# A change to a kernel

A Trainium2 kernel in raw Bass. Each change is traced through the code before it is run; then its result is given, and at the end why.

## The inputs

From the reference program:

~~~python
D_MODEL = 1024
BATCH = 1
SEQ = 512
DEPTH = 1
RWKV_HEADS = 8
RWKV_HEAD = 64
RWKV_WIDTH = RWKV_HEADS * RWKV_HEAD
DECAY_LORA = 64
AAA_LORA = 64
GATE_LORA = 128
RWKV_COLS = 3 * RWKV_WIDTH + DECAY_LORA + AAA_LORA + GATE_LORA
RWKV_SPLITS = [RWKV_WIDTH, 2 * RWKV_WIDTH, 3 * RWKV_WIDTH,
               3 * RWKV_WIDTH + DECAY_LORA, 3 * RWKV_WIDTH + DECAY_LORA + AAA_LORA]
DECAY_SCALE = 0.606531
LN_X_EPS = 64e-5
ATT_HEADS = 8
ATT_HEAD = 64
ATT_WIDTH = ATT_HEADS * ATT_HEAD
ATT_COLS = 3 * ATT_WIDTH
MOBA_BLOCK = 256
MOBA_TOPK = 3
Q_BLOCK = 128
ROPE_THETA = 10000.0
GATE_COLS = 2 * D_MODEL
IN_COLS = RWKV_COLS + ATT_COLS + GATE_COLS
N_GROUPS = 4
EXPERTS_PER_GROUP = 8
N_EXPERTS = N_GROUPS * EXPERTS_PER_GROUP
EXPERT_TOPK = 2
D_EXPERT = D_MODEL // 2
NORM_EPS = 1e-6
NEG_INF = -1e30
kernel_name = 'hybrid_rwkv7_moba_hmoe'
~~~

The reference program's inputs, by name, type and shape:

~~~text
x: float32 [1, 512, 1024]
c: float32 [1, 1024]
w_ada: float32 [1, 1024, 6144]
b_ada: float32 [1, 6144]
ln1_g: float32 [1, 1024]
ln2_g: float32 [1, 1024]
w_in: float32 [1, 1024, 5376]
mu_shift: float32 [1, 1792]
w0: float32 [1, 512]
w_lora_up: float32 [1, 64, 512]
a0: float32 [1, 512]
a_lora_up: float32 [1, 64, 512]
g_lora_up: float32 [1, 128, 512]
k_k: float32 [1, 512]
k_a: float32 [1, 512]
r_k: float32 [1, 8, 64]
lnx_g: float32 [1, 512]
lnx_b: float32 [1, 512]
q_norm_g: float32 [1, 64]
k_norm_g: float32 [1, 64]
w_br_rwkv: float32 [1, 512, 1024]
w_br_moba: float32 [1, 512, 1024]
w_out: float32 [1, 1024, 1024]
w_rg: float32 [1, 1024, 4]
b_rg: float32 [1, 4]
w_re: float32 [1, 1024, 32]
b_re: float32 [1, 32]
w1: float32 [1, 32, 1024, 512]
w3: float32 [1, 32, 1024, 512]
w2: float32 [1, 32, 512, 1024]
~~~

## The kernel

This version passes the check below. Parts that the changes do not touch are left out, as marked.

~~~python
import numpy as np
import concourse.bass as bass
from concourse import mybir
from contextlib import ExitStack
P = 128
SEQ, D = 512, 1024
TT = SEQ // P
KT = D // P
HD = 64
HEADS = 8
W = HEADS * HD
CT = W // P
# ... lines 13 to 24 left out
def shape_constants():
# ... lines 26 to 52 left out
    parts["first_wins"] = np.broadcast_to(NEXP - np.arange(NEXP), (P, NEXP))
    parts["pass_starts"] = np.broadcast_to(SLOTS * np.arange(1, SEQ // SLOTS), (P, SEQ // SLOTS - 1))
    token = i[:, None, None, None] + P * np.arange(TT)[None, None, :, None]
    parts["token_next"] = np.broadcast_to(1 + token, (P, 2, TT, 1)).reshape(P, 2 * TT)
    parts["centre"] = eye - same / HD
    at, cols = {}, 0
    for k, v in parts.items():
        at[k] = (cols, v.shape[1])
        cols += v.shape[1]
    return np.ascontiguousarray(np.concatenate([np.asarray(v, np.float32) for v in parts.values()], 1)), at
CONSTS, CONST_AT = shape_constants()
VECS = [("mu_shift", 14)] + [(n, CT) for n in ("w0", "a0", "k_k", "k_a", "r_k", "lnx_g", "lnx_b")] + [("b_ada", 2 * KT), ("ln1_g", KT), ("c", KT)]
VEC_AT = {n: (sum(k for _, k in VECS[:i]), k) for i, (n, k) in enumerate(VECS)}
VEC_COLS = sum(k for _, k in VECS)
def hybrid_layer(nc, A, out):
    f32, f32r, i32, u32, bf16 = mybir.dt.float32, mybir.dt.float32r, mybir.dt.int32, mybir.dt.uint32, mybir.dt.bfloat16
    ALU, ACT, AX = mybir.AluOpType, mybir.ActivationFunctionType, mybir.AxisListType
    IOA = bass.IndirectOffsetOnAxis
    ctx = ExitStack()
    with ctx:
        def sem(name):
            return ctx.enter_context(nc.semaphore(name))
# ... lines 75 to 92 stand in the diff
        bank = [banks[i // 2][:, i % 2, :] for i in range(8)]
        def const(name, parts=P):
            at, n = CONST_AT[name]
            return consts[0:parts, at:at + n]
        ident = const("ident")
        first = ExitStack()
        sb = pool_of(first)
        ring = sb("ring", [P, NRING, KT, 512])
        hT = sb("hT", [P, KT, SEQ])
        zr = sb("zr", [P, 14, SEQ])
        ahat = sb("ahat", [P, CT, SEQ])
        bhat = sb("bhat", [P, CT, SEQ])
        qkv = sb("qkv", [P, TT, 3 * W])
        tokm = sb("tokm", [P, TT, CT, 4, P])
        cols = sb("cols", [P, VEC_COLS + 14 + 4 + 16])
        small = sb("small", [P, 64])
        eps_x, eps2 = small[:, 60:61], small[:, 58:59]
        vec = {n: cols[:, at:at + k] for n, (at, k) in VEC_AT.items()}
        mu, bias1, ln1, c_col = vec["mu_shift"], vec["b_ada"], vec["ln1_g"], vec["c"]
        mu1 = cols[:, VEC_COLS:VEC_COLS + 14]
        col = dict(vec, k_a1=cols[:, VEC_COLS + 14:VEC_COLS + 18])
# ... lines 114 to 119 stand in the diff
        ADA_ORDER = [0, 2, 1, 3]
        ada_turn = ADA_ORDER.index
        def ada_rows_of(n):
            t, i = ((2, 2), (2, 3), (3, 2), (3, 1))[ada_turn(n)]
            return tokm[:, t, i, :, :].rearrange("p a b -> p (a b)")
        row_heads = small[:, 56:57]
        warm = hT[:, 0, 0:P]
        xp = [ring[:, 2, i, :] for i in range(8)]
        xs = [mod[:, i, :] for i in range(8)]
        lora_wa = tokm[:, 3, 3, :, :].rearrange("p a b -> p (a b)")
        decay_end = sb("decay_end", [P, CT, NCH])
        decay_end2 = sb("decay_end2", [P, TT, HEADS])
        flat = ring[:, :, :, :].rearrange("p s k n -> p (s k n)")
        def group_part(k, at, n, heads=4):
            return flat[:, 3072 * k + at:3072 * k + at + n].rearrange("p (h n) -> p h n", h=heads)
        NG = 4
        FORMS = [flat[:, 3072 * k:3072 * k + 1024].rearrange("p (f h n) -> p f h n", f=4, h=4) for k in range(NG)]
        INV, INVT = ([group_part(k, at, 256) for k in range(NG)] for at in (1024, 1280))
        PP, XX, WU, HH = ([group_part(k, at, n) for k in range(NG)] for at, n in ((1536, 256), (1792, 256), (2048, 512), (2560, 256)))
        GG, QQ = PP, INV
        HH_OF = [flat[:, 6144 * i:6144 * i + 6144].rearrange("p (g n) -> p g n", g=2)[:, :, 2560:2816] for i in range(2)]
        STATE = xs[0].rearrange("p (h n) -> p h n", h=HEADS)
        DECAYS = mod[:, 1:5, :].rearrange("p a n -> p (a n)").rearrange("p (s h n) -> p s h n", s=TT, h=HEADS)
# ... lines 143 to 163 left out
        w_ring = keep("w_ring", [P, 5, KT * DE])
        picked = keep("picked", [P, 2, D])
        xT = keep("xT", [P, KT, 2 * SLOTS])
        w_ab = keep("w_ab", [P, KT * DE])
        w_qkv = keep("w_qkv", [P, KT * DE])
        silu_a, hid = (keep(n, [SLOTS, DE]) for n in ("silu_a", "hid"))
        hidT = keep("hidT", [P, 4, SLOTS])
        slot_rows = keep("slot_rows", [SLOTS, NPASS], i32)
        row_weight = keep("row_weight", [SLOTS, NPASS])
        now = keep("now", [P, 2], i32)
        passes = keep("passes", [1, 1 + MAXOV], i32)
        pair_slots = keep("pair_slots", [P, NEXP // 2], i32)
        keep("w_pad", [P, 600 + NPASS - NEXP // 2])
        w_tok = keep("w_tok", [P, 2, KT * DE])
        W1_IN = [w_ab[:, :], w_tok[:, 1, :], w_ring[:, 4, :]]
        W3_IN = [w_tok[:, 0, :], w_ring[:, 1, :], w_qkv[:, :]]
        W2_IN = [w_ring[:, 2, :], w_ring[:, 3, :], w_ring[:, 0, :]]
        w13_view = lambda flat: flat.rearrange("p (k n) -> p k n", k=KT)
        w2_view = lambda flat: flat.rearrange("p (k n) -> p k n", k=4)
        h2 = W3_IN[2].rearrange("p (t n) -> p t n", t=TT)
        first_w1 = (ada_buf[:, :, :].rearrange("p k n -> p (k n)"), mod[:, 4:6, :].rearrange("p k n -> p (k n)"))
        ys = mod[0:SLOTS, 2:6, :].rearrange("p (b a) n -> p b (a n)", b=2)
        rt_at = CONST_AT["causal2"][0]
# ... lines 187 to 192 stand in the diff
            xT_flat[:, 0:512], xT_flat[:, 512:1024], rt[:, 1024:1536], qkv.rearrange("p t n -> p (t n)")[:, 4096:4608])]
        h2T = lambda t, k: h2T_low[:, k, P * t:P * t + P] if k < 4 else h2T_high[t][:, k - 4, :]
        w_route, b_route = rt[:, 0:KT * NR].rearrange("p (k n) -> p k n", n=NR), rt[:, 288:288 + NR]
        L = rt[:, 324:324 + TT * NR].rearrange("p (t n) -> p t n", n=NR)
        stats = [rt[:, 468 + 4 * i:472 + 4 * i] for i in range(20)]
        ln_stat = rt[:, 548:564]
        square_sc = rt[:, 1408:1920]
        h2t_bank = lambda t, n: bank[((2, 3), (1, 4))[t % 2][n]]
        gsel, gtmp = (rt[:, 564 + 16 * i:580 + 16 * i].rearrange("p (t n) -> p t n", n=GROUPS) for i in range(2))
        counts, over, over_to, over_from = (rt[:, 596 + 32 * i:628 + 32 * i] for i in range(4))
        ones32 = rt[:, 724:756]
        spare = rt[:, 996:997]
        steps = rt[:, 772:772 + NEXP * (SEQ // SLOTS - 1)].rearrange("p (n s) -> p n s", s=SEQ // SLOTS - 1)
        pass_tmp = rt[0:1, 756:772]
        values = rt[:, 1024:1024 + 2 * TT * 2 * NEXP].rearrange("p (k t c n) -> p (k t) c n", k=2, t=TT, c=2)
        slot_hot = rt2[:, 512:1024].rearrange("p (j s) -> p j s", s=SLOTS)
        empty = rt[0:SLOTS, 1024 + 512:1024 + 512 + NEXP]
        pair_empty = rt[:, 1568:1568 + NEXP // 2]
        token_row, token_hot_over = rt[:, 0:512], rt[0:SLOTS, 1024:1536]
        all_ones, over_token, pair_token = rt[:, 1024:1536], rt[0:SLOTS, 1864:1864 + MAXOV], rt[:, 1880:1880 + NEXP // 2]
        pair_rows = mod[:, 2:4, :].rearrange("p a n -> p (a n)")
        rows_hi, rows_lo = pairs_r[:, 0:1024], pairs_r[:, 1024:2048]
        pair_hot = [pairs_r[:, 2048 + 512 * i:2560 + 512 * i] for i in range(2)]
        LE, CAND, _, _, PICKS = (rt2[:, 128 * i:128 * i + 128].rearrange("p (t n) -> p t n", n=NEXP) for i in range(5))
# ... lines 217 to 222 left out
        s_bias2, ada_used, s_ada2 = sem("s_bias2"), sem("ada_used"), sem("s_ada2")
        ring_in = [sem(f"ring_in{i}") for i in range(NRING + 5)]
        ada_ld = [sem(f"ada_ld{i}") for i in range(NADA // 2)] + ring_in[5:8]
        ada_in, ada_mm, ada_out = sem("ada_in"), sem("ada_mm"), sem("ada_out")
# ... lines 227 to 237 left out
        qk_mm, qk_a = sem("qk_mm"), sem("qk_a")
        s_mm, max_v, exp_a = sem("s_mm"), sem("max_v"), sem("exp_a")
        gn_done, rsum_v = sem("gn_done"), sem("rsum_v")
        cut_a, cut_v = sem("cut_a"), sem("cut_v")
        pt_mm, pt_a, pv_mm, pv_out = sem("pt_mm"), sem("pt_a"), sem("pv_mm"), sem("pv_out")
        s_ln2, s_route_w, ssq2, var2, h2_v = (sem(n) for n in (
            "s_ln2", "s_route_w", "ssq2", "var2", "h2_v"))
        h2_stored, h2t_mm, h2t_a, logit_mm, picks_v, rank_mm = (sem(n) for n in (
            "h2_stored", "h2t_mm", "h2t_a", "logit_mm", "picks_v", "rank_mm"))
        exp_in, exp_out, fresh_v, slots_v, slots_mm, gather_v = (sem(n) for n in (
            "exp_in", "exp_out", "fresh_v", "slots_v", "slots_mm", "gather_v"))
        s_first_w1 = sem("s_first_w1")
        out_count = lambda j: j + 1 + (1 if j >= TT + 2 else 0)
        w1_in, w3_in, w2_in = ([sem(f"{n}_in{c}") for c in range(NSLOT)] for n in ("w1", "w3", "w2"))
        rows_in, xt_mm, xt_a = [sem(f"rows_in{b}") for b in range(2)], sem("xt_mm"), sem("xt_a")
        up_mm, silu_done, hid_v, ht_mm, ht_a, w2_mm = (sem(n) for n in (
            "up_mm", "silu_done", "hid_v", "ht_mm", "ht_a", "w2_mm"))
        y_v, rows_cut_a, rows_cut_v, prod_mm, prod_v = sem("y_v"), sem("rows_cut_a"), sem("rows_cut_v"), sem("prod_mm"), sem("prod_v")
        ov_now, ov_ready, ov_in, ov_rows, ov_xt, ov_xe = (sem(n) for n in (
            "ov_now", "ov_ready", "ov_in", "ov_rows", "ov_xt", "ov_xe"))
        ov_mm, ov_half, ov_hid, ov_ht, ov_hte, ov_y, ov_ys, ov_out = (sem(n) for n in (
            "ov_mm", "ov_half", "ov_hid", "ov_ht", "ov_hte", "ov_y", "ov_ys", "ov_out"))
# ... lines 260 to 265 stand in the diff
        bonus_in, forms_done = sem("bonus_in"), sem("forms_done")
        turn_mm, turn_a, prep_done = sem("turn_mm"), sem("turn_a"), sem("prep_done")
        solve_mm, solve_v, solve_a = ([sem(f"{n}{k}") for k in range(NG)] for n in ("solve_mm", "solve_v", "solve_a"))
        w13_in = (solve_mm, solve_v, solve_a)
        w2_part = ((w1_in[0], w1_in[2]), (w1_in[1], w3_in[0], w3_in[1], w3_in[2]))
        IN_PARTS = (*range(NSLOT, NSLOT + 4), *range(NEXP - 4, NEXP))
        whole_before = lambda e: sum(i % NSLOT == e % NSLOT and i not in IN_PARTS for i in range(min(e, NEXP)))
        parts_count = lambda e: sum(16 if i == NSLOT else 32 for i in IN_PARTS if i <= e and i % NSLOT == e % NSLOT)
        w1_count = lambda e: 16 * whole_before(e) + (16 if e % NSLOT == 2 else 0)
        w3_count = lambda e: 16 * whole_before(e) + (16 if e % NSLOT else 0)
        W2_PART_BASE = tuple(tuple((w1_count if s is w1_in[c] else w3_count)(NEXP // NSLOT * NSLOT + NSLOT + c) for s in row for c in range(NSLOT) if s in (w1_in[c], w3_in[c])) for row in w2_part)
        chain_mm, chain_v, s_de2, out_y, out_a = sem("chain_mm"), sem("chain_v"), sem("s_de2"), sem("out_y"), sem("out_a")
        gn_mm, gn_v, gn_a = sem("gn_mm"), sem("gn_v"), sem("gn_a")
        w_ada = A["w_ada"].rearrange("b p (k n) -> b p k n", k=KT)
        R0, R1, R2, T0, ZR, QF, MF = 0, 1, 2, 3, 5, 6, 7
        flat_of = {R0: ring[:, 0, :, :].rearrange("p k n -> p (k n)"), R1: ring[:, 1, :, :].rearrange("p k n -> p (k n)"),
                   R2: ring[:, 2, :, :].rearrange("p k n -> p (k n)"), T0: tokm[:, 0:2, :, :, :].rearrange("p t c a b -> p (t c a b)"),
                   ZR: zr[:, 0:KT, :].rearrange("p k n -> p (k n)"), QF: qkv[:, :, :].rearrange("p t n -> p (t n)"), MF: mod[:, :, :].rearrange("p a n -> p (a n)")}
        part_of = {R0: ring_r[:, 0, :, :].rearrange("p k n -> p (k n)"), R1: ring_r[:, 1, :, :].rearrange("p k n -> p (k n)"),
                   T0: tokm_r[:, 0:2, :, :].rearrange("p t c q n -> p (t c q n)"),
                   QF: mid_r[:, 2 * CT * SEQ:], MF: mod_r[:, :, :].rearrange("p a n -> p (a n)")}
        FIRST = [("ada", 0, R1), ("ada", 2, T0), ("z", 0, R0), ("z", 1, QF), ("ada", 1, ZR), ("ada", 3, R2), ("z", 2, R1), ("z", 3, R0), ("z", 4, QF),
                 ("att", 0, R1), ("att", 1, R0), ("att", 2, MF), ("att", 3, R1), ("att", 4, R0), ("att", 5, MF)]
        FREE_FOR = {("z", 1): (first_act, TT), ("z", 2): (ada_mm, 1), ("z", 3): (z_mm, 2), ("z", 4): (z_mm, 5), ("att", 0): (z_mm, 8),
# ... lines 290 to 331 left out
        CUT_OF = {c[0]: n for n, c in enumerate(CUT)}
        CUT_AFTER = {0: 1, KT - 2: 2, KT + 1: 3, KT + 5: 4}
        Z_CUTS = 2 * 5 + KT + 2 * 6
        z_cut_count = lambda n: 2 * n + (0, 4, KT)[min(n, 2)]
        z_half_count = lambda n, half: ((0, 6), (5, 7))[n][half] if n < 2 else z_cut_count(n) + half
        h_cut_count = lambda k: k + (4 if k >= 4 else 1)
        att_cut_count = lambda n: z_cut_count(5) + 2 * n
        cut_count = lambda n: Z_CUTS + 2 * n + (KT if n == 5 else 0)
        def cut_views(i):
            return tuple(slot_flat(v, ring_r, tokm_r).rearrange("p (k n) -> p k n", k=KT) for v in (CUT[CUT_OF[i]][1], slot_of[i]))
        h_hi, h_lo = x_r[:, :, :], hT_r[:, :, :]
        m_hi, m_lo = hT_r[:, :, :], zr_r[:, 0:KT, :]
        qkv_r = mid_r[:, 2 * CT * SEQ:].rearrange("p (t n) -> p t n", t=TT)
        br_hi = qkv_r[:, :, 0:D]
        y_hi = (zr_r[:, 8:8 + CT, :], qkv_r[:, :, D:D + SEQ])
        y_lo = tuple(mid_r[:, CT * SEQ * b:CT * SEQ * (b + 1)].rearrange("p (k n) -> p k n", k=CT) for b in range(2))
        y_of = (ahat, bhat)
        br_item = lambda b: N_BEFORE_MERGE + 3 * b
        br_lo = lambda b: ring_r[:, slot_of[br_item(b)], :, :].rearrange("p k n -> p (k n)").rearrange("p (k n) -> p k n", k=CT)
        quarter = lambda q: slice(256 * q, 256 * q + 256)
        BR_CUT_AT = (10, 11, 12, 13)
        Z_TILES = [12, 13] + [4 * a + ct for ct in range(CT) for a in (1, 0, 2)]
# ... lines 354 to 359 stand in the diff
            for t in range(TT):
                sp.dma_start(x[:, t, :], A["x"][P * t:P * t + P, :]).then_inc(s_sum[t], 16)
            for kind, n, buf in FIRST:
                if (kind, n) in FREE_FOR:
                    sp.wait_ge(*FREE_FOR[kind, n])
                if kind == "ada":
                    src = w_ada[n]
                else:
                    src = A["w_mix"][:, MIX_AT[kind, n]:MIX_AT[kind, n] + KT * mix_n(kind, n)].rearrange("p (k n) -> p k n", k=KT)
                if (kind, n) == ("ada", 2):
                    sp.dma_start(first_view(kind, n)[:, 0:4, :], src[:, 0:4, :]).then_inc(ring_in[buf], 16)
                    sp.dma_start(first_view(kind, n)[:, 4:KT, :], src[:, 4:KT, :]).then_inc(s_ada2, 16)
                    continue
                sp.dma_start(first_view(kind, n), src).then_inc(ring_in[buf], 16)
                if (kind, n) == ("ada", 3):
                    sp.dma_start(lora_wa[0:64, :], A["w_lora_up"]).then_inc(s_lora_w, 16)
                    sp.dma_start(lora_wa[64:128, :], A["a_lora_up"]).then_inc(s_lora_w, 16)
            sp.wait_ge(att_mm, 12)
            sp.dma_start(lora_g, A["g_lora_up"]).then_inc(s_lora_w, 16)
            def ada_pieces(first, last):
                for q in range(first, last):
                    if q >= NADA:
                        sp.wait_ge(ada_used, q - NADA + 1)
                    n, k = 4 + q // KT, q % KT
                    sp.dma_start(ada_buf[:, q % NADA, :], w_ada[n, :, k, :]).then_inc(ada_ld[q % NADA], 16)
            for i, (src, _, _) in enumerate(items):
# ... lines 386 to 404 left out
                k, n = src.shape[1:]
# ... lines 406 to 434 left out
            sp.wait_ge(ada_used, 8 * KT)
# ... lines 436 to 493 left out
        def _(act):
            act.dma_start(cols[:, 0:VEC_COLS], A["vecs"]).then_inc(s_vecs, 16)
            act.dma_start(ident, A["consts"][:, 0:P]).then_inc(s_vecs, 16)
            act.wait_ge(dve_chain, 1)
            act.activation(small[:, 28:29], one, ACT.Sqrt)
# ... lines 499 to 507 left out
            act.activation(rstd_rows, bank[7][:, :], ACT.Copy).then_inc(first_act, 1)
            def cut_hi(dst, src):
                act.activation(dst, src, ACT.Copy).then_inc(cut_a, 1)
# ... lines 511 to 535 left out
            act.dma_start(consts[:, P:], A["consts"][:, P:]).then_inc(s_const, 16)
            def scaled(j):
                act.wait_ge(z_mm, j + 1)
                act.activation(zr[:, Z_TILES[j], :], z_bank(j)[:, :], ACT.Copy, scale=mu1[:, Z_TILES[j]:Z_TILES[j] + 1]).then_inc(z_scaled, 1)
            def turn_copy(ct, t):
                act.wait_ge(turn_mm, TT * ct + t + 1)
                act.activation(tokm[:, t, ct, :, :].rearrange("p a b -> p (a b)"), bank[7][:, :], ACT.Copy).then_inc(turn_a, 1)
            def att_copy(g):
                h, t = g // 2, 2 * (g % 2)
                act.wait_ge(att_mm, g + 1)
                act.activation(qkv[:, t:t + 2, 256 * h:256 * h + 256], bank[4 + g % 3][:, :].rearrange("p (t n) -> p t n", t=2), ACT.Copy).then_inc(att_out, 1)
# ... lines 547 to 557 left out
            def key_factors(ct):
# ... lines 559 to 562 left out
                act.activation(ahat[:, ct, :], zr[:, 4 + ct, :], ACT.Copy, scale=col["k_k"][:, ct:ct + 1]).then_inc(prep_a, 1)
# ... lines 564 to 639 left out
            for half in range(2):
                for ev in A_EVENTS:
# ... lines 642 to 644 left out
                    for k in range(NG):
# ... lines 646 to 657 left out
                        act.activation(dst.rearrange("p h n -> p (h n)"), src, ACT.Copy).then_inc(solve_a[k], 1)
                if half == 0:
                    act.activation(ident_bf, ident, ACT.Copy)
                    act.activation(mask_bf, const("diag_mask"), ACT.Copy)
                for n in range(4):
# ... lines 663 to 665 left out
                    act.activation(ahat[:, :, CH * at:CH * at + CH], bank[2 * n + 1][:, 0:256].rearrange("p (c t) -> p c t", c=CT), ACT.Copy).then_inc(out_a, 1)
            def turned_qk(i):
                j = QK_ORDER[i]
                act.wait_ge(qk_mm, i + 1)
                act.activation((qT, kT)[j // 4][:, j % 4, :], bank[QK_BANK[i]][:, :], ACT.Copy, scale=(1.0 if j // 4 else -HD ** -0.5)).then_inc(qk_a, 1)
            def gate_out(ct):
# ... lines 672 to 674 left out
                act.activation(gates[ct], bank[GATE_BANK[ct]][:, :], ACT.Copy).then_inc(gn_a, 1)
# ... lines 676 to 680 left out
            act.activation(small[:, 57:58], one, ACT.Exp)
# ... lines 682 to 689 left out
            def turned_probs(u):
# ... lines 691 to 694 left out
                act.activation(PROBT[u % 2][:, :, 0:n], banks[2][:, :, 0:n], ACT.Copy).then_inc(pt_a, 1)
# ... lines 696 to 704 left out
            def cut_branch(dst, src):
                act.activation(dst, src, ACT.Copy).then_inc(br_a, 1)
            def cut_branch_weights(b, q):
                if q == 0:
                    ring_wait(act, br_item(b))
                cut_branch(br_hi[:, :, quarter(q)], slot_view(br_item(b), CT)[:, :, quarter(q)])
            exps(0)
            gate_out(0)
            gate_out(1)
            exps(1)
            for u in range(NUNIT):
                turned_probs(u)
                if u + 2 < NUNIT:
                    exps(u + 2)
                if u in GATE_AT:
                    gate_out(GATE_AT[u])
                if u in QK_AT:
                    turned_qk(QK_AT[u])
                if u in BR_CUT_AT:
                    cut_branch_weights(0, BR_CUT_AT.index(u))
            cut_item(0)
# ... lines 726 to 731 stand in the diff
                    act.wait_ge(mg_v, j - 1)
# ... lines 733 to 738 stand in the diff
                        cut_branch(y_hi[1][:, k, :], bhat[:, k, :])
                if j == 5:
                    for q in range(2):
                        cut_branch_weights(1, q)
                if j == KT:
                    for q in range(2, 4):
                        cut_branch_weights(1, q)
                if j in CUT_AFTER:
                    cut_item(CUT_AFTER[j])
            ada_copy(10)
            ada_copy(11)
            for k in range(KT):
                act.wait_ge(mg_v, KT + k + 1)
                if k == 0:
                    act.wait_ge(mg_mm, 2 * KT)
                cut_hi(m_hi[:, k, :], merged[:, k, :])
            cut_item(5)
            def half_square(n, t):
                act.wait_ge(x2_done, TT * n + t + 1)
                if n or t:
                    act.wait_ge(ssq2, TT + 2 * t if n else t)
                act.activation(square_sc, x[:, t, 512 * n:512 * n + 512], ACT.Square,
                               accum_out=ln_stat[:, 4 * n + t:4 * n + t + 1]).then_inc(ssq2, 1)
            def turned_h2(t, n):
                act.wait_ge(h2t_mm, 2 * t + n + 1)
                if (t, n) == (2, 1):
                    act.wait_ge(ssq2, 3 * TT)
                act.activation(h2T_high[t] if n else h2T_low[:, :, P * t:P * t + P], h2t_bank(t, n)[:, :].rearrange("p (k n) -> p k n", k=4), ACT.Copy).then_inc(h2t_a, 1)
            def store_h2(t):
                act.wait_ge(h2_v, 2 * t + 2)
                act.dma_start(h2_table[P * t:P * t + P, :], h2[:, t, :]).then_inc(h2_stored, 16)
            def norm_root(t):
                half_square(1, t)
                act.wait_ge(var2, t + 1)
# ... lines 773 to 796 left out
            def turn_pair(p):
                act.wait_ge(xt_mm, p + 1)
                for half in range(2):
                    act.activation(xT[:, 4 * half:4 * half + 4, :], turned(half), ACT.Copy).then_inc(xt_a, 1)
            turn_pair(0)
            for e in range(NEXP):
# ... lines 803 to 807 left out
                act.activation(hidT[:, :, :].rearrange("p k n -> p (k n)"), bank[4][:, 0:4 * SLOTS], ACT.Copy).then_inc(ht_a, 1)
                if e and e % 2 == 0:
                    if e > 2:
                        act.wait_ge(prod_mm, TT * (e // 2 - 1))
                    for n in range(2):
                        act.wait_ge(y_v, 2 * (e - 1) + n + 1)
                        act.activation(rows_hi[:, 512 * n:512 * n + 512], pair_rows[:, 512 * n:512 * n + 512], ACT.Copy).then_inc(rows_cut_a, 1)
            n_over = act.value_load(passes[0:1, 0:1], min_val=0, max_val=MAXOV)
            with act.If(n_over > 0):
                with act.Fori(0, n_over) as j:
                    act.wait_ge(ov_xt, j + 1)
                    act.activation(xT[:, :, 0:SLOTS], turned_over, ACT.Copy).then_inc(ov_xe, 1)
# ... lines 820 to 822 left out
                    act.activation(hidT[:, :, :].rearrange("p k n -> p (k n)"), bank[4][:, 0:4 * SLOTS], ACT.Copy).then_inc(ov_hte, 1)
        @block.gpsimd
        def _(pool):
# ... lines 826 to 849 left out
            for i in range(2 * TT):
                t, q = i // 2, heads(qkv[:, i // 2, W * (i % 2):W * (i % 2) + W])
                bc = lambda ap: ap.unsqueeze(1).to_broadcast([P, HEADS, ap.shape[1]])
                cos2, sin2 = (bc(const(n)[:, HD * t:HD * t + HD]) for n in ("cos2", "sin2"))
                seq(pool.tensor_tensor(q, q, ssq[:, 8 * i:8 * i + 8].unsqueeze(2).to_broadcast([P, HEADS, HD]), ALU.mult))
# ... lines 855 to 865 left out
            seq(pool.memset(mod[:, :, :], 0.0))
            pool.dma_start(mod[0:1, :, :].rearrange("p a b -> p (a b)"), A["b_ada"][2 * D:6 * D].rearrange("(a n) -> a n", a=1)).then_inc(s_bias2, 16)
            for ct in range(CT):
# ... lines 869 to 874 left out
                pool.tensor_tensor(y_lo[0][:, ct, :], y_, y_hi[0][:, ct, :].bitcast(f32), ALU.subtract).then_inc(gn_done, 1)
# ... lines 876 to 879 left out
            pool.tensor_tensor(gtmp, L[:, :, 0:GROUPS], stats[0].unsqueeze(2).to_broadcast([P, TT, GROUPS]), ALU.subtract).then_inc(fresh_v, 1)
# ... lines 881 to 891 left out
                gather(p)
            n_over = pool.value_load(passes[0:1, 0:1], min_val=0, max_val=MAXOV)
            with pool.If(n_over > 0):
                with pool.Fori(0, n_over) as j:
                    pool.wait_ge(ov_ready, j + 1)
                    pool.sem_inc(past, 1)
                    pool.tensor_copy(now[0:SLOTS, 0:1], slot_rows[:, bass.ds(j + NEXP, 1)]).then_inc(ov_now, 1)
                    pool.wait_ge(ov_now, j + 1)
                    pool.sem_inc(past, 1)
                    pool.indirect_dma_start(picked[0:SLOTS, 0, :], None, h2_table, IOA(now[0:SLOTS, 0:1].bitcast(u32), 0),
                                            bounds_check=SEQ - 1, oob_is_err=False).then_inc(ov_rows, 16)
        @block.vector
        def _(dve):
            made = [0]
            def seq(ins):
                made[0] += 1
                ins.then_inc(dve_chain, 1)
                dve.wait_ge(dve_chain, made[0])
            dve.memset(eps_x, LN_X_EPS)
            dve.memset(eps2, NORM_EPS)
            dve.memset(one, 1.0)
            dve.memset(warm, 1.0)
# ... lines 914 to 919 stand in the diff
            def ada_copy(n):
                dve.wait_ge(ada_mm, ADA_ROWS_AT[n])
                dve.tensor_copy(ada_rows_of(n), bank[1][:, :]).then_inc(ada_in, 1)
            dve.wait_ge(first_act, TT)
            dve.tensor_scalar(small[:, 20:24], small[:, 16:20], 1.0 / D, NORM_EPS, ALU.mult, ALU.add).then_inc(first_dve, 1)
            dve.wait_ge(first_act, ROOTS_AT)
            dve.reciprocal(small[:, 24:28], small[:, 28:32]).then_inc(first_dve, 1)
            def turned_x(k):
                dve.wait_ge(first_turned, 3 if k == KT - 1 else 1)
                dve.tensor_tensor(hT[:, k, :], bank[turn_bank[k]][:, :], rstd_rows, ALU.mult).then_inc(turned_dve, 1)
            halves = lambda ap: ap.rearrange("p (a b i) -> p a b i", a=2, b=2)
            def mod1_half(b):
                dve.wait_ge(ada_mm, ADA_COLS_AT[2 + b])
                seq(dve.tensor_tensor(halves(mod1)[:, :, b, :], halves(bank[0][:, 0:16])[:, :, b, :], halves(bias1)[:, :, b, :], ALU.add))
                c = slice(4 * b, 4 * b + 4)
                dve.scalar_tensor_tensor(scale1[:, c], scale1[:, c], 1.0, ln1[:, c], ALU.add, ALU.mult).then_inc(first_dve, 1)
            dve.wait_ge(first_act, SPREAD_AT)
            for k in range(KT - 2):
                turned_x(k)
            ada_copy(0)
            turned_x(KT - 2)
            turned_x(KT - 1)
            ada_copy(2)
            dve.wait_ge(turned_dve, KT)
            def cut_lo(dst, src, hi_, n):
                dve.wait_ge(cut_a, n)
                dve.tensor_tensor(dst, src, hi_.bitcast(f32), ALU.subtract).then_inc(cut_v, 1)
# ... lines 947 to 978 left out
            def decay_sums(ct):
# ... lines 980 to 982 left out
                dve.tensor_tensor(xp[0], xp[3], xp[0], ALU.subtract).then_inc(eprev_in, 1)
# ... lines 984 to 1007 left out
            def ended_forms(ct):
                if ct:
                    dve.wait_ge(turn_mm, TT * ct)
                end = decay_end[:, ct, :].unsqueeze(2).to_broadcast([P, NCH, CH])
# ... lines 1012 to 1055 left out
            def bc4(name):
                return const(name).unsqueeze(1).to_broadcast([P, 4, CH])
            def f4(ap):
                return ap.rearrange("p (h n) -> p h n", h=4)
            causal = const("causal2").rearrange("p (i n) -> p i n", i=2).unsqueeze(2).to_broadcast([P, 2, 4, CH])
# ... lines 1061 to 1067 left out
            def chunk_decays():
# ... lines 1069 to 1074 left out
                dve.tensor_tensor(DECAYS.rearrange("p s h n -> p (s h) n"), const("eye2").unsqueeze(1).to_broadcast([P, TT * HEADS, CH]),
                                  decay_end2.rearrange("p s h -> p (s h)").unsqueeze(2).to_broadcast([P, TT * HEADS, CH]), ALU.mult).then_inc(s_de2, 1)
# ... lines 1077 to 1165 left out
            def cut_branch(dst, src, hi_, n):
                dve.wait_ge(br_a, n)
                dve.tensor_tensor(dst, src, hi_.bitcast(f32), ALU.subtract).then_inc(br_v, 1)
# ... lines 1169 to 1173 left out
            row_max(1)
            normalised(0)
            norm_inverse(1)
            for u in range(NUNIT):
                if u + 2 < NUNIT:
                    row_max(u + 2)
                if u + 1 < NUNIT:
                    normalised(u + 1)
                if u - 1 in BR_CUT_AT:
                    cut_branch_weights(0, BR_CUT_AT.index(u - 1))
                if u:
                    y_att(u - 1)
                if u in SPREAD_GN_AT:
                    normed(SPREAD_GN_AT[u])
            y_att(NUNIT - 1)
            cut_item(0)
            def ada_piece(q):
                n, k = q // KT, q % KT
                dve.wait_ge(ada_ld[q % NADA], 16 * (ADA_LD_AT[q % NADA] + q // NADA + 1))
                if q:
                    dve.wait_ge(ada_used, q)
# ... lines 1195 to 1204 stand in the diff
                else:
                    seq(dve.tensor_tensor(msc[j % 2], msc[j % 2], bank[j % 2][:, :], ALU.mult))
                    dve.tensor_tensor(merged[:, ct, :], merged[:, ct, :], msc[j % 2], ALU.add).then_inc(mg_v, 1)
                if j == 2:
                    for k in range(CT):
                        cut_branch(y_lo[1][:, k, :], bhat[:, k, :], y_hi[1][:, k, :], 4 + k + 1)
                if j == 5:
                    for q in range(2):
                        cut_branch_weights(1, q)
                if j == KT:
                    for q in range(2, 4):
                        cut_branch_weights(1, q)
                if j in CUT_AFTER:
                    cut_item(CUT_AFTER[j])
            for k in range(KT):
                cut_lo(m_lo[:, k, :], merged[:, k, :], m_hi[:, k, :], cut_count(4) + 2 + k + 1)
            cut_item(5)
            shift2, a2 = (mod[:, i:i + 2, :].rearrange("p a n -> p (a n)") for i in (2, 4))
            dve.wait_ge(s_ln2, 16)
            dve.wait_ge(ada_out, 8)
            seq(dve.scalar_tensor_tensor(a2, a2, 1.0, ln2_bc, ALU.add, ALU.mult))
            dve.wait_ge(s_x, 16)
            out_sc = qkv.rearrange("p t n -> p (t n)")[:, 4096:6144].rearrange("p (i n) -> p i n", i=4)
            def residual(j):
                n, t = j // TT, j % TT
                dve.wait_ge(out_mm, out_count(j))
                if j >= 4:
                    dve.wait_ge(x2_done, j - 3)
                elif j == 0:
                    dve.wait_ge(mg_v, 2 * KT)
                seq(dve.tensor_tensor(out_sc[:, j % 4, :], bank[4 + t][:, :], mod[:, n, :], ALU.mult))
                xx = x[:, t, 512 * n:512 * n + 512]
                dve.tensor_tensor(xx, xx, out_sc[:, j % 4, :], ALU.add).then_inc(x2_done, 1)
            def norm2(t):
                dve.wait_ge(ssq2, TT + 2 * t + 1)
                dve.tensor_tensor(ln_stat[:, 8 + t:9 + t], ln_stat[:, t:t + 1], ln_stat[:, 4 + t:5 + t], ALU.add).then_inc(var2, 1)
                dve.wait_ge(ssq2, TT + 2 * t + 2)
                seq(dve.reciprocal(ln_stat[:, 12 + t:13 + t], ln_stat[:, 12 + t:13 + t]))
# ... lines 1243 to 1256 left out
            def of_token(i):
                return stats[i].unsqueeze(2).to_broadcast([P, TT, NEXP])
            def const4(name, n=NEXP):
                return const(name)[:, 0:n].unsqueeze(1).to_broadcast([P, TT, n])
            def pick(dst, values, top, cand, n):
                t4 = stats[top].unsqueeze(2).to_broadcast([P, TT, n])
# ... lines 1263 to 1266 left out
                seq(dve.tensor_tensor(dst, cand, stats[19].unsqueeze(2).to_broadcast([P, TT, n]), ALU.is_equal))
            dve.wait_ge(s_route_w, 64)
            dve.wait_ge(logit_mm, 1)
            seq(dve.tensor_tensor(L, bank[0][:, 0:3 * TT * NR].rearrange("p (t c n) -> p t c n", t=TT, c=3)[:, :, 0, :],
                                  b_route.unsqueeze(1).to_broadcast([P, TT, NR]), ALU.add))
# ... lines 1272 to 1276 left out
            seq(dve.tensor_tensor(by_group(LE), by_group(L[:, :, GROUPS:NR]), gsel.unsqueeze(3).to_broadcast([P, TT, GROUPS, EPG]), ALU.add))
# ... lines 1278 to 1281 left out
            second = tops[:, :, 1:2].to_broadcast([P, TT, NEXP])
# ... lines 1283 to 1288 left out
            dve.tensor_tensor(PICKS, PLACE, places[:, :, 1:2].to_broadcast([P, TT, NEXP]), ALU.is_ge).then_inc(picks_v, 1)
# ... lines 1290 to 1292 left out
            of_pick = lambda ap, n: ap.unsqueeze(2).to_broadcast([P, 2 * TT, n])
            dve.tensor_tensor(stats[5].unsqueeze(2), tops[:, :, 1:2], tops[:, :, 0:1], ALU.subtract).then_inc(exp_in, 1)
            for k in range(2):
                ins = dve.tensor_tensor(picks[:, k, :, :], PLACE, places[:, :, k:k + 1].to_broadcast([P, TT, NEXP]), ALU.is_equal)
# ... lines 1297 to 1303 left out
            ranks = bank[1][:, 0:TT * NEXP].rearrange("p (t n) -> p t n", n=NEXP).unsqueeze(1).to_broadcast([P, 2, TT, NEXP])
            slots = const("slot_id").unsqueeze(1).to_broadcast([P, 2 * TT, SLOTS])
# ... lines 1306 to 1332 left out
            def of_starts(ap, n):
                return ap.unsqueeze(2).to_broadcast([P, n, NS]), starts.unsqueeze(1).to_broadcast([P, n, NS])
# ... lines 1335 to 1338 left out
            seq(dve.tensor_tensor(over_from, over_to, over, ALU.subtract))
            seq(dve.tensor_tensor(flat_prod, hot, over_from.unsqueeze(1).to_broadcast([P, 2 * TT, NEXP]), ALU.mult))
# ... lines 1341 to 1349 left out
            seq(dve.tensor_tensor(over_hot, const("over_id").unsqueeze(1).to_broadcast([P, 2 * TT, MAXOV]), of_pick(start, MAXOV), ALU.is_equal))
# ... lines 1351 to 1363 left out
            gate2 = mod[0:SLOTS, 6:8, :]
# ... lines 1365 to 1383 left out
            def rows_cut(p):
                for n in range(2):
                    c = slice(512 * n, 512 * n + 512)
                    dve.wait_ge(rows_cut_a, 2 * p + n + 1)
                    dve.tensor_tensor(rows_lo[:, c], pair_rows[:, c], rows_hi[:, c].bitcast(f32), ALU.subtract).then_inc(rows_cut_v, 1)
# ... lines 1389 to 1435 left out
        def _(pe):
            def ada_products(n):
# ... lines 1438 to 1440 left out
                for k in range(KT):
# ... lines 1442 to 1444 left out
                    mm = pe.matmul(bank[1][g:g + 32, :], small[:, 8 + k:9 + k].to_broadcast([P, 32]), first_view("ada", n)[:, k, :], start=(k < 4), stop=(k >= 4))
                mm.then_inc(ada_mm, 1)
            def ada_columns(n):
# ... lines 1448 to 1450 left out
                mm.then_inc(ada_mm, 1)
# ... lines 1452 to 1464 left out
            for t in range(TT):
                mm = pe.matmul(bank[7][:, t * P:t * P + P], small[:, 24 + t:25 + t].to_broadcast([P, P]), ident, start=True, stop=True)
# ... lines 1467 to 1741 left out
            def spread_inverse(ct):
                rows = slice(HD * (ct // 2), HD * (ct // 2) + HD)
                for h in range(2):
                    c = 32 * ct + 16 * h
                    mm = pe.matmul(bank[7][HD * h:HD * h + HD, :], ident[rows, c:c + 1].to_broadcast([HD, HD]), gn_inverse[rows, :], start=True, stop=True)
# ... lines 1747 to 1830 left out
                    spread_inverse(2)
                elif u == 9:
                    pe.wait_ge(gn_v, 5)
                    spread_inverse(3)
            weighted(NUNIT - 1)
            def project(j):
                b, ct = j // KT, j % KT
                pe.wait_ge(br_v, 8 * b + ct // 2 + 1)
                if j >= 2:
                    pe.wait_ge(mg_v, j - 1)
                if j == 0:
                    pe.wait_ge(gn_done, CT)
                for k in range(CT):
                    mm = three_passes(bank[j % 2][:, :], (br_hi, br_lo(b)), (y_hi[b], y_lo[b]), k, slice(P * ct, P * ct + P), slice(0, SEQ), nk=CT)
                if j == KT - 1:
                    mm.then_inc(br_mm, 1)
            def gate(j):
                b, ct = j // KT, j % KT
                i = N_BEFORE_MERGE + 3 * b + 1 + ct // 4
                pe.wait_ge(cut_v, cut_count(CUT_OF[i]) + 2)
                for k in range(KT):
                    mm = three_passes(bank[2 + j % 2][:, :], cut_views(i), (h_hi, h_lo), k,
# ... lines 1853 to 1862 stand in the diff
                for ct in range(KT):
# ... lines 1864 to 1870 stand in the diff
            def turn_h2(t):
                for n in range(2):
                    pe.wait_ge(h2_v, 2 * t + n + 1)
                    if t >= 2:
                        pe.wait_ge(h2t_a, 2 * t - 3 + n)
                    for k in range(4 * n, 4 * n + 4):
                        mm = pe.transpose(h2t_bank(t, n)[:, P * (k % 4):P * (k % 4) + P], h2[:, t, k * P:k * P + P], ident)
                    mm.then_inc(h2t_mm, 1)
            thrice = bank[0][:, 0:3 * TT * NR].rearrange("p (t c n) -> p t c n", t=TT, c=3)
            def run_dense(n, onto=bank[5]):
                for _ in range(n):
                    pe.matmul(onto.rearrange("p (a n) -> p a n", a=4), ident, ident.unsqueeze(1).to_broadcast([P, 4, P]), start=True, stop=True)
            def logits(t):
                for k in range(KT):
                    if k % 4 == 0:
                        pe.wait_ge(h2t_a, 2 * t + k // 4 + 1)
                    mm = pe.matmul(thrice[:, t, :, :], h2T(t, k), w_route[:, k, :].unsqueeze(1).to_broadcast([P, 3, NR]),
                                   start=(k == 0), stop=(k == KT - 1))
                return mm
            def out_part(n, t, ks):
                for k in ks:
# ... lines 1892 to 2072 left out
def kernel(**inputs):
# ... lines 2074 to 2079 left out
    for name in _INS:
        a = _np.ascontiguousarray(inputs[name])
        a = a.reshape(a.shape[1:])
        arrays[f"in_{name}"] = a
        A[name] = nc.dram_tensor(f"in_{name}", a.shape, _mybir.dt.from_np(a.dtype), kind="ExternalInput").ap()
    arrays["in_vecs"] = _np.ascontiguousarray(_np.concatenate(
        [_np.asarray(inputs[n]).reshape(-1)[:k * P].reshape(k, P).T for n, k in VECS], axis=1))
    A["vecs"] = nc.dram_tensor("in_vecs", (P, VEC_COLS), _mybir.dt.float32, kind="ExternalInput").ap()
# ... lines 2088 to 2091 left out
    by_block = lambda w, n: _np.ascontiguousarray(w.reshape(-1, P, w.shape[1] // n, n).transpose(2, 1, 0, 3).reshape(w.shape[1] // n, P, -1))
# ... lines 2093 to 2095 left out
    for name in ("w_mix", "w_gate", "w_ada", "w_out", "w_br_rwkv", "w_br_moba"):
        A[name] = nc.dram_tensor(f"in_{name}", arrays[f"in_{name}"].shape, _mybir.dt.float32, kind="ExternalInput").ap()
    arrays["in_consts"] = CONSTS
    A["consts"] = nc.dram_tensor("in_consts", CONSTS.shape, _mybir.dt.float32, kind="ExternalInput").ap()
# ... lines 2100 to 2103 left out
~~~

## The check

Each version is built for the chip and then run in the instruction-level simulator with its race detector on. The run must end, and the outputs must be finite and agree with the reference within bounds. A version can fail by a data race, a semaphore race, a deadlock, NaN or inf, wrong values, a read of memory that it has not written, or a refusal by the build. The simulator fills memory that was never written with NaN and refuses most reads of bytes that still belong to an earlier tile.

## Change 1, to the kernel above

~~~diff
--- before.py
+++ after.py
@@ -75,18 +75,19 @@
         def pool_of(stack):
             return lambda name, shape, dt=f32: stack.enter_context(nc.sbuf_tensor(name, shape, dt))
         keep = pool_of(ctx)
-        consts = keep("consts", [P, CONSTS.shape[1]])
         NRING = 3
         NADA = 6
         parts_stack = ExitStack()
         sbr = pool_of(parts_stack)
+        consts_r = sbr("consts_r", [P, CONSTS.shape[1]], f32r)
         mod_r, x_r, ring_r, hT_r, zr_r = (sbr(n, shape, f32r) for n, shape in (
             ("mod_r", [P, 8, 512]), ("x_r", [P, KT, 512]), ("ring_r", [P, NRING, KT, 512]), ("hT_r", [P, KT, SEQ]), ("zr_r", [P, 14, SEQ])))
         mid_r = sbr("mid_r", [P, 2 * CT * SEQ + TT * 3 * W], f32r)
         tokm_r = sbr("tokm_r", [P, TT, CT, 4, P], f32r)
-        sbr("small_r", [P, 240], f32r)
+        small_r = sbr("small_r", [P, 240], f32r)
         pairs_r = sbr("pairs_r", [P, NADA * 512], f32r)
         parts_stack.close()
+        consts = keep("consts", [P, CONSTS.shape[1]])
         mod = keep("mod", [P, 8, 512])
         x = keep("x", [P, TT, D])
         banks = [ctx.enter_context(nc.psum_tensor(f"banks{i}", [P, 2, 512], f32)) for i in range(4)]
@@ -114,6 +115,7 @@
         mod1 = cols[:, VEC_COLS + 18:VEC_COLS + 34]
         shift1, scale1 = mod1[:, 0:KT], mod1[:, KT:2 * KT]
         one = small[:, 59:60]
+        one_r = small_r[:, VEC_COLS + 34 + 48:VEC_COLS + 34 + 49]
         squares = qkv[:, :, 0:D]
         rstd_rows = bhat[:, 0, :]
         turn_bank = (1, 0, 2, 3, 4, 5, 6, 7)
@@ -187,6 +189,7 @@
         rt = consts[:, rt_at:rt_at + 1920]
         rt2 = mod[:, 0:2, :].rearrange("p a n -> p (a n)")
         NR = GROUPS + NEXP
+        sums_hi, sums_lo = (consts_r[:, rt_at + 384 + 512 * i:rt_at + 896 + 512 * i] for i in range(2))
         xT_flat = xT[:, :, :].rearrange("p k n -> p (k n)")
         h2T_low = picked[:, :, :].rearrange("p b (a n) -> p (b a) n", n=SEQ)
         h2T_high = [ap.rearrange("p (k n) -> p k n", k=4) for ap in (
@@ -260,6 +263,7 @@
         s_sum, s_final = [sem(f"s_sum{t}") for t in range(TT)], sem("s_final")
         hot_v, last_mm = sem("hot_v"), sem("last_mm")
         past = sem("past")
+        sums_a, sums_v = sem("sums_a"), sem("sums_v")
         s_lora_w, s_act_in = sem("s_lora_w"), sem("s_act_in")
         lora_mm, prep_mm, prep_a = sem("lora_mm"), sem("prep_mm"), sem("prep_a")
         scan_done, eprev_in = sem("scan_done"), sem("eprev_in")
@@ -354,6 +358,7 @@
         z_bank = lambda j: bank[(4, 5, 6, 7, 3)[j] if j < 5 else 4 + (j - 5) % 3]
         ADA_LD_AT = [0] * (NADA // 2) + [sum(w == v for _, _, w in FIRST) for v in (ZR, QF, MF)]
         ADA_Q = (22, 38, 54, 64)
+        ADA_BY = (*range(0, 45, 4), 49, 54, 59, 64, 64)
         block = ctx.enter_context(nc.Block())
         @block.sync
         def _(sp):
@@ -726,6 +731,11 @@
             def ada_copy(n):
                 act.wait_ge(ada_mm, n + 5)
                 act.activation(mod[:, n - 4, :], bank[4 + n % 4][:, :], ACT.Copy).then_inc(ada_out, 1)
+            def sums_high(n):
+                act.wait_ge(ada_used, KT * (n - 3))
+                if n > 4:
+                    act.wait_ge(ada_mm, n + 4)
+                act.activation(sums_hi, mod[:, n - 4, :], ACT.Copy).then_inc(sums_a, 1)
             for j in range(2 * KT):
                 act.wait_ge(mg_mm, j + 1)
                 if j >= 2:
@@ -733,6 +743,10 @@
                 act.activation(msc[j % 2], bank[2 + j % 2][:, :], ACT.Sigmoid).then_inc(mg_sig, 1)
                 if j >= 4 and j % 2 == 0:
                     ada_copy(2 + j // 2)
+                if j % 2 and j < 15:
+                    sums_high(4 + j // 2)
+                if j == 14:
+                    sums_high(11)
                 if j == 2:
                     act.wait_ge(pv_out, NUNIT)
                     for k in range(CT):
@@ -914,6 +928,7 @@
             dve.memset(row_heads, 0.0).then_inc(dve_chain, 1)
             made[0] += 1
             dve.wait_ge(dve_chain, made[0])
+            dve.tensor_copy(one_r, one)
             for g in range(4):
                 ins = dve.memset(row_heads[32 * g:32 * g + 1, :], 1.0)
             seq(ins)
@@ -1195,10 +1210,17 @@
                 else:
                     dve.wait_ge(s_bias2, 16)
                 dve.scalar_tensor_tensor(mod[:, n, :], ada_buf[:, q % NADA, :], small[:, 8 + k:9 + k], mod[:, n, :], ALU.mult, ALU.add).then_inc(ada_used, 1)
+            def sums_low(n):
+                dve.wait_ge(sums_a, n - 3)
+                dve.tensor_tensor(sums_lo, mod[:, n - 4, :], sums_hi.bitcast(f32), ALU.subtract).then_inc(sums_v, 1)
             for j in range(2 * KT):
                 ct = j % KT
-                for q in range(4 * j, 4 * j + 4):
+                if j >= 2 and j % 2 == 0:
+                    sums_low(3 + j // 2)
+                for q in range(ADA_BY[j], ADA_BY[j + 1]):
                     ada_piece(q)
+                if j == 15:
+                    sums_low(11)
                 dve.wait_ge(mg_sig, j + 1)
                 if j < KT:
                     dve.tensor_tensor(merged[:, ct, :], msc[j % 2], bank[j % 2][:, :], ALU.mult).then_inc(mg_v, 1)
@@ -1853,10 +1875,11 @@
                                       slice(P * (ct % 4), P * (ct % 4) + P), slice(0, SEQ))
                 mm.then_inc(mg_mm, 1)
             def ada_rows(n):
-                pe.wait_ge(ada_used, KT * (n - 3))
+                pe.wait_ge(sums_v, n - 3)
                 if n >= 8:
                     pe.wait_ge(ada_out, n - 7)
-                pe.matmul(bank[4 + n % 4][:, :], one.to_broadcast([P, P]), mod[:, n - 4, :], start=True, stop=True).then_inc(ada_mm, 1)
+                pe.matmul(bank[4 + n % 4][:, :], one_r.to_broadcast([P, P]), sums_hi, start=True, stop=False)
+                pe.matmul(bank[4 + n % 4][:, :], one_r.to_broadcast([P, P]), sums_lo, start=False, stop=True).then_inc(ada_mm, 1)
             for b in range(2):
                 project(KT * b)
                 project(KT * b + 1)
@@ -1864,7 +1887,7 @@
                     if ct >= 2:
                         project(KT * b + ct)
                     gate(KT * b + ct)
-                    if ct % 2 and KT * b + ct > 1:
+                    if ct % 2 == 0 and KT * b + ct:
                         ada_rows(3 + (KT * b + ct) // 2)
             ada_rows(11)
             pe.wait_ge(pv_out, NUNIT)
~~~

### Trace

1. The diff, in its order.
 - `consts` moves below `parts_stack.close()`; `consts_r` (f32r, same shape) opens the parts stack; `small_r` gets a name.
 - `one_r` names one column of `small_r`.
 - `sums_hi`, `sums_lo` name `consts_r` columns rt_at+384..896 and rt_at+896..1408.
 - Semaphores `sums_a` and `sums_v` are new; `ADA_BY` is a 17-entry table.
 - ACT gets `sums_high`, called at odd j below 15 and at j == 14.
 - DVE gets a copy into `one_r`, plus `sums_low` and the new piece schedule.
 - PE `ada_rows` becomes two f32r matmuls waiting on `sums_v`; it moves from odd to even j.

2. Do the aliases still line up? Before, `consts` lay first and the `_r` parts followed it. Now `consts_r` takes the same columns, the parts follow, the stack closes, and `consts` is allocated at the same base with the same size; `mod` and `x` follow at `mod_r` and `x_r`. No offset moves and no space is added.

3. Where is `one_r`? VEC_COLS is 14 + 7·4 + 16 + 8 + 8 = 74, so the column is 74 + 34 + 48 = 156. `cols` is 108 wide. The width 240 equals 112 + 64 + 32 + 32 (`small`, `decay_end`, `decay_end2`), which suggests that 108 is padded to 112. The column is then `small[44]`, or `small[48]` without padding. Printed uses of `small` are 8..16, 16..32 and 56..60; neither column is among them. Users in left-out lines cannot be ruled out.

4. Who writes `one_r` before it is read? `dve.memset(one, 1.0)` is followed by an incrementing memset and `dve.wait_ge(dve_chain, made[0])`, and only then comes `dve.tensor_copy(one_r, one)`. The value is 1.0, exact in any rounding. PE reads it only after `sums_v`, which DVE raises far later on its in-order queue.

5. The piece schedule: `range(0, 45, 4)` gives 12 values, 0 to 44, at indices 0 to 11; then 49, 54, 59, 64, 64 at 12 to 16. DVE does 44..49 at j=11, 49..54 at 12, 54..59 at 13, 59..64 at 14 and none at 15. All 64 are covered once, and index 16 exists.

6. Order of n. ACT: j=1→4, 3→5, 5→6, 7→7, 9→8, 11→9, 13→10, 14→11, so `sums_a` reaches n-3 after n. DVE: j=2→4, 4→5, ..., 14→10, 15→11. PE: j=2→4, 4→5, 6→6, 8→7, 10→8, 12→9, 14→10, then 11 after the loops. All three agree, eight times each.

7. First trips: can they hang? DVE at j=0 and 1 brings `ada_used` to 8 before waiting for `mg_sig` 2. ACT at j=1 issues the sigmoid, then `sums_high(4)` waits for `ada_used` 8: met. DVE at j=2 waits for `sums_a` 1: met. PE after gate(2) waits for `sums_v` 1, and DVE gives it before asking for `mg_sig` 3, which needs only gate(2). ACT at j=3 waits for `ada_used` 16 (DVE, j=3 pieces, before its wait) and `ada_mm` 9. `ada_copy(4)` waits for n+5 = 9 after `ada_rows(4)`, so the base is 8 and 9 is that same matmul. No cycle.

8. Middle trip. ACT at j=9 runs `sums_high(8)`: `ada_used` 40 comes from DVE's j=9 pieces 36..40. `ada_mm` 12 is `ada_rows(7)` after gate(8), which wants `sums_v` 4 from DVE's j=8, which wants `sums_a` 4 from ACT's j=7. Only then does ACT reach `cut_item(3)`; gate(12) is later. PE at j=10, n=8, waits for `ada_out` 1, from ACT's j=4. It closes.

9. Last trips. ACT at j=13 needs `ada_used` 56: DVE reaches 59 in its j=13. It needs `ada_mm` 14, `ada_rows(9)` after gate(12), fed by DVE's j=12. At j=14 ACT issues the sigmoid, `ada_copy(9)` (`ada_mm` 14), then `sums_high(11)`: `ada_used` 64 from DVE's j=14 pieces and `ada_mm` 15 from `ada_rows(10)`. That one needs `sums_v` 7, which DVE raises at the head of j=14, and `ada_out` 3 from ACT's j=8. DVE at j=15 waits for `sums_a` 8, then `mg_sig` 16. `ada_rows(11)` waits for `sums_v` 8 and `ada_out` 4, both given.

10. Is the single pair of sum buffers overwritten under a reader? `sums_high(n)` waits for `ada_mm` n+4, the second matmul of n-1; the Trainium skill's TensorE page says matmuls start and complete in program order, so the first has read too. `sums_low(n)` waits for `sums_a`, which comes after that, and DVE's previous read of `sums_hi` lies before the same matmul. `ada_copy(n)` overwrites `mod[:, n-4, :]` only after `ada_mm` n+5, hence after both readers.

11. Banks 4 to 7 are now written one j earlier. Does an attention reader still hold one? `turned_probs` reads `banks[2]` on ACT before its merge loop, and `y_att(NUNIT - 1)` runs on DVE before its loop. `wait_ge(sums_v, 1)` follows both queues, ACT through `sums_a`. The later ring of four banks keeps `ada_out` n-7.

12. Does rt+384..1408 still hold something live? First write: ACT at j=1 after `mg_mm` 2, so after project(0), which waits for `gn_done` CT and follows all attention products. The RWKV and attention constants are spent on PE, ACT and DVE; Pool has reached its last branch cut. Route weights sit in rt 0..324 and `square_sc` starts at 1408, so neither overlaps. `L`, `stats`, `ln_stat`, `ones32` and h2T's rt[1024:1536] do overlap. `ln_stat` and `h2T` are written by ACT after `ada_copy(11)`, or by DVE behind `ssq2`; `L` waits for `logit_mm`. Pool lines 876 to 879, the place of `ln2_bc` and the setters of `ones32` are left out; no printed line touches the area within the window.

13. Legality and value. Both matmul operands are f32r, written as f32r by ACT and DVE; K=128, N=512, one bank. `start=True, stop=False`, then `start=False, stop=True` is one group, with no other matmul into that bank between. `sums_hi.bitcast(f32)` recovers the rounded part, so hi + lo carries nearly the fp32 value. The stationary is a step-0 broadcast; the earlier line did this in fp32, and the TensorE page's column step range for fast weight load includes 0.

14. Weighing. Every count, order and overwrite in print closes. The riskiest new access is the write of `sums_hi` over the constants, closed by `act.wait_ge(mg_mm, j + 1)` behind `pe.wait_ge(gn_done, CT)`. What remains open is unseen use of the `one_r` column, or of rt 384..1408 during the merge. The forecast is a pass.

Verdict before the run: it passes the check (chance of passing: 77 in 100).

### Result

The version passed the check. It also gave the right result on a Trainium2 chip.

## Why change 1 passed

A near version read memory that it had not written, or went out of bounds:

~~~text
RuntimeError: Attempt to read data for sbuf tensor small_r (id: 14) accessed memory that's uninitialized
~~~

From that version to this one:

~~~diff
--- before.py
+++ after.py
@@ -116,5 +116,5 @@
         shift1, scale1 = mod1[:, 0:KT], mod1[:, KT:2 * KT]
         one = small[:, 59:60]
-        one_r = small_r[:, VEC_COLS + 34 + 59:VEC_COLS + 34 + 60]
+        one_r = small_r[:, VEC_COLS + 34 + 48:VEC_COLS + 34 + 49]
         squares = qkv[:, :, 0:D]
         rstd_rows = bhat[:, 0, :]
@@ -359,4 +359,5 @@
         ADA_LD_AT = [0] * (NADA // 2) + [sum(w == v for _, _, w in FIRST) for v in (ZR, QF, MF)]
         ADA_Q = (22, 38, 54, 64)
+        ADA_BY = (*range(0, 45, 4), 49, 54, 59, 64, 64)
         block = ctx.enter_context(nc.Block())
         @block.sync
@@ -743,6 +744,8 @@
                 if j >= 4 and j % 2 == 0:
                     ada_copy(2 + j // 2)
-                if j >= 3 and j % 2:
-                    sums_high(3 + j // 2)
+                if j % 2 and j < 15:
+                    sums_high(4 + j // 2)
+                if j == 14:
+                    sums_high(11)
                 if j == 2:
                     act.wait_ge(pv_out, NUNIT)
@@ -758,5 +761,4 @@
                     cut_item(CUT_AFTER[j])
             ada_copy(10)
-            sums_high(11)
             ada_copy(11)
             for k in range(KT):
@@ -927,4 +929,5 @@
             made[0] += 1
             dve.wait_ge(dve_chain, made[0])
+            dve.tensor_copy(one_r, one)
             for g in range(4):
                 ins = dve.memset(row_heads[32 * g:32 * g + 1, :], 1.0)
@@ -1213,8 +1216,10 @@
             for j in range(2 * KT):
                 ct = j % KT
-                for q in range(4 * j, 4 * j + 4):
+                if j >= 2 and j % 2 == 0:
+                    sums_low(3 + j // 2)
+                for q in range(ADA_BY[j], ADA_BY[j + 1]):
                     ada_piece(q)
-                    if j >= 3 and j % 2 and q == 4 * j + 1:
-                        sums_low(3 + j // 2)
+                if j == 15:
+                    sums_low(11)
                 dve.wait_ge(mg_sig, j + 1)
                 if j < KT:
@@ -1234,5 +1239,4 @@
                 if j in CUT_AFTER:
                     cut_item(CUT_AFTER[j])
-            sums_low(11)
             for k in range(KT):
                 cut_lo(m_lo[:, k, :], merged[:, k, :], m_hi[:, k, :], cut_count(4) + 2 + k + 1)
@@ -1884,5 +1888,5 @@
                         project(KT * b + ct)
                     gate(KT * b + ct)
-                    if ct % 2 and KT * b + ct > 1:
+                    if ct % 2 == 0 and KT * b + ct:
                         ada_rows(3 + (KT * b + ct) // 2)
             ada_rows(11)
~~~

The easiest place to break is the stationary operand `one_r.to_broadcast([P, P])`. It names one column of `small_r`, an f32r view laid over `cols`, `small` and their neighbours.

In the near version `one_r` was `small_r[:, VEC_COLS + 34 + 59:VEC_COLS + 34 + 60]`, and the line `dve.tensor_copy(one_r, one)` was absent. Column 74 + 34 + 59 = 167 equals `small[59]` only if `cols`, 108 wide, is not padded. The width 240 fits 112 + 64 + 32 + 32, so column 167 is likely `small[55]`, which no printed line writes. The message names `small_r` and uninitialized memory, which fits; it gives no instruction, but in the code shown only `one_r` names a part of `small_r`, and only the matmuls of `ada_rows` read it.

The passing version writes the column through its own name, with `one` completed behind `dve.wait_ge(dve_chain, made[0])`. Where the column falls then matters only for overlap: with that padding, column 156 is `small[44]`, free in the printed lines. PE reads it behind `sums_v`.

The rule comes from the message and the check: for most reads, the bytes must first be written, and through the name that reads them. The reuse of `sums_hi` holds through `act.wait_ge(ada_mm, n + 4)`.

The trace in hindsight. Step 4 decided it: the copy into `one_r` precedes every PE read, and the near version lacked exactly that copy. Step 3 found the padding to 112 that explains why column 167 would miss `one`. The recounts hold: pieces 0 to 63 covered once, eight sums on each queue, `ada_mm` base 8, `ada_out` 3 and 4 in time. Steps 3 and 12 left open unseen users of the `one_r` column and of `rt` 384 to 1408; the pass shows no wrong result from either. Step 8 places `gate(12)` after `cut_item(3)` without the cut table in print.

To carry over. When a matmul operand becomes a column of an f32r view laid over other tensors, check that some instruction writes that column through the view's own name before the first read, and recompute its index with the padding of the tensors beneath it.
